# A change to a kernel

A Trainium2 kernel in raw Bass. Each change is traced through the code before it is run; then its result is given, and at the end why.

## The inputs

From the reference program:

~~~python
D_MODEL = 1024
BATCH = 1
SEQ = 256
DEPTH = 2
N_HEADS = 8
HEAD_DIM = D_MODEL // N_HEADS
ROT_DIM = HEAD_DIM // 4
ROPE_THETA = 500000.0
D_FF = ((8 * D_MODEL // 3 + 255) // 256) * 256
MOBA_BLOCK = 256
MOBA_TOPK = 3
MOBA_Q_CHUNK = 64
SB_Q_BLOCK = 128
N_A_LAYERS = DEPTH // 2
N_B_LAYERS = DEPTH - N_A_LAYERS
DEEPNORM_ALPHA = (2.0 * DEPTH) ** 0.25
DEEPNORM_BETA = (8.0 * DEPTH) ** -0.25
LN_EPS = 1e-5
N_SUB = 3
NEG_INF = -1e30
kernel_name = 'yoco_moba_stickbreak_macaron_deepnorm_adaln'
_drawn_inputs = setup_inputs
def setup_inputs(seed: int = 0) -> dict:
    key = jax.random.key(seed)
    ks = jax.random.split(key, 14)
    d, f = D_MODEL, D_FF
    nrm = jax.random.normal
    return {
        'x': nrm(ks[0], (BATCH, SEQ, d), jnp.float32),
        'c': nrm(ks[1], (BATCH, d), jnp.float32),
        'w_ada': nrm(ks[2], (DEPTH, d, 3 * N_SUB * d), jnp.float32) * (0.1 * d ** -0.5),
        'b_ada': nrm(ks[3], (DEPTH, 3 * N_SUB * d), jnp.float32) * 0.01,
        'ln_g': 1.0 + 0.02 * nrm(ks[4], (DEPTH, N_SUB, d), jnp.float32),
        'ln_b': 0.02 * nrm(ks[5], (DEPTH, N_SUB, d), jnp.float32),
        'w_ffn_in': nrm(ks[6], (DEPTH, 2, d, 2 * f), jnp.float32) * d ** -0.5,
        'w_ffn_out': nrm(ks[7], (DEPTH, 2, f, d), jnp.float32) * (f ** -0.5 * DEEPNORM_BETA),
        'w_qkv_a': nrm(ks[8], (N_A_LAYERS, d, 3 * d), jnp.float32) * d ** -0.5,
        'w_q_b': nrm(ks[9], (N_B_LAYERS, d, d), jnp.float32) * d ** -0.5,
        'w_kv_ada': nrm(ks[10], (d, 2 * d), jnp.float32) * (0.1 * d ** -0.5),
        'b_kv_ada': nrm(ks[11], (2 * d,), jnp.float32) * 0.01,
        'w_kv_b': nrm(ks[12], (d, 2 * d), jnp.float32) * d ** -0.5,
        'w_o': nrm(ks[13], (DEPTH, d, d), jnp.float32) * (d ** -0.5 * DEEPNORM_BETA),
    }
def setup_inputs(seed=0):
    import zlib
    import numpy as np
    out = dict(_drawn_inputs(seed))
    spreads = {}
    factors = {'b_ada': 8.0, 'b_kv_ada': 8.0}
    for name, (base, spread) in spreads.items():
        noise = np.random.default_rng([zlib.crc32(name.encode()), seed]).standard_normal(out[name].shape)
        drawn = base * np.exp(spread * noise) if base else spread * noise
        out[name] = __import__('jax').numpy.asarray(drawn.astype(out[name].dtype))
    for name, factor in factors.items():
        out[name] = (out[name] * factor).astype(out[name].dtype)
    return out
~~~

## The kernel

This version passes the check below. Parts that the changes do not touch are left out, as marked.

~~~python
from contextlib import ExitStack
import numpy as np
import concourse.bass as bass
from concourse import mybir
F32 = mybir.dt.float32
F32R = mybir.dt.float32r
BF16 = mybir.dt.bfloat16
ACT = mybir.ActivationFunctionType
ALU = mybir.AluOpType
AX = mybir.AxisListType
P = 128
D = 1024
SEQ = 256
KT = D // P
TT = SEQ // P
HEADS = 8
DH = D // HEADS
ROT = DH // 4
DFF = 2816
STEPS = DFF // 256
# ... lines 21 to 24 left out
CH = 2048
RAW = 5
STAGED = 8
SPL = 5
MODS = 9
# ... lines 30 to 42 left out
KV = 2
ORDER = [(0, 0), (0, 1), (0, 3), (0, 4), (0, 6), (0, 7), (0, 2), (0, 5),
         (KV, 0), (KV, 1), (1, 0), (1, 1), (0, 8),
         (1, 3), (1, 4), (1, 6), (1, 7), (1, 2), (1, 5), (1, 8)]
UNITS = len(ORDER)
BIAS_AT = [{0: 0, KV: MODS, 1: MODS + 2}[layer] + j for layer, j in ORDER]
def unit(layer, j):
    return ORDER.index((layer, j))
H_OF = [(unit(0, 0), unit(0, 1), None),
# ... lines 52 to 54 left out
        (unit(1, 0), unit(1, 1), None),
        (unit(1, 3), unit(1, 4), 3),
# ... lines 57 to 65 stand in the diff
C_ALL = 768
NORM_OF_FFN = [0, 2, 3, 5]
LAST_CHUNK = [N_FFN[0] + FFN_CHUNKS - 1, N_WO[0] + 3, N_FFN[1] + FFN_CHUNKS - 1,
              N_FFN[2] + FFN_CHUNKS - 1, N_WO[1] + 3, N_FFN[3] + FFN_CHUNKS - 1]
# ... lines 70 to 75 stand in the diff
PAIRS = IN_PAIR[0] + QKV_PAIRS + IN_PAIR[1] + KV_PAIRS + IN_PAIR[2] + Q_PAIRS + IN_PAIR[3]
PROJECTIONS = QKV_PAIRS + KV_PAIRS + Q_PAIRS
# ... lines 78 to 89 stand in the diff
    USE_ORDER += [list(range(N_QKV, N_FFN[1])), list(range(N_KV, N_FFN[2])), list(range(N_Q, N_FFN[3])), []][_f]
def used(n):
    return USE_ORDER.index(n) + 1
# ... lines 93 to 100 left out
def build(nc, x, c, w_ada, b_ada, ln_g, ln_b, w_ffn_in, w_ffn_out, w_qkv_a, w_q_b,
          w_kv_ada, b_kv_ada, w_kv_b, w_o, consts, out):
    ctx = ExitStack()
    with ctx:
        def sb(name, shape, dt=F32):
            return ctx.enter_context(nc.sbuf_tensor(name, shape, dt))
        def sem(name):
            return ctx.enter_context(nc.semaphore(name))
        raw = sb("raw", [P, RAW, CH])
        w_hi = sb("w_hi", [P, SPL, CH], F32R)
        w_lo = sb("w_lo", [P, SPL, CH], F32R)
        ada = sb("ada", [P, 2, 1024])
        acc = sb("acc", [P, 1024])
        x_sb = sb("x_sb", [P, TT, D])
# ... lines 115 to 119 left out
        tmp = sb("tmp", [P, 1536])
# ... lines 121 to 124 left out
        qT = sb("qT", [P, HEADS, SEQ])
        kT = sb("kT", [P, HEADS, SEQ])
        v_sb = sb("v_sb", [P, TT, D])
        cst = sb("cst", [P, C_ALL])
        modT = sb("modT", [P, UNITS, KT])
        coef = sb("coef", [P, len(H_OF), 2, KT])
        rowsT = sb("rowsT", [P, 256])
        cond = sb("cond", [P, 8])
        total = sb("total", [P, 2 * TT])
        nmean = sb("nmean", [P, TT])
        sq = sb("sq", [P, TT])
# ... lines 136 to 141 stand in the diff
        mx = sb("mx", [P, HEADS, 2])
        nmx = sb("nmx", [P, HEADS, 2])
        rs = sb("rs", [P, HEADS, 2])
# ... lines 145 to 151 stand in the diff
        strict = cst[:, C_STRICT:C_STRICT + P]
        keep = cst[:, C_KEEP:C_KEEP + P]
# ... lines 154 to 156 left out
        silu_t = [tmp[:, 1024:1280], tmp[:, 0:256]]
        a_full = [tmp[:, 1280:1536], tmp[:, 256:512]]
# ... lines 159 to 166 left out
        psum = ctx.enter_context(nc.psum_tensor("psum", [P, 8, 512], F32))
        gu = [psum[:, 0, :], psum[:, 1, :]]
        misc = [psum[:, 2, :], psum[:, 3, :]]
        misc2 = psum[:, 2:4, :].rearrange("p b n -> p (b n)")
        y = [psum[:, 4 + i, :] for i in range(4)]
        y_tok = [psum[:, 4 + 2 * t:6 + 2 * t, :].rearrange("p b n -> p (b n)") for t in range(TT)]
        raw_in = [sem(f"raw_in{i}") for i in range(RAW)]
        w_hi_ready = sem("w_hi_ready")
# ... lines 175 to 187 stand in the diff
        c_in = sem("c_in")
        rows_in = sem("rows_in")
        set_up = sem("set_up")
        cond_ready = sem("cond_ready")
# ... lines 192 to 194 left out
        turned = sem("turned")
        h_act = sem("h_act")
        h_dve = sem("h_dve")
        h_hi_ready = sem("h_hi_ready")
        h_lo_ready = sem("h_lo_ready")
        coef_ready = sem("coef_ready")
        silu_ready = sem("silu_ready")
        a_ready = sem("a_ready")
        a_hi_ready = sem("a_hi_ready")
        a_lo_ready = sem("a_lo_ready")
        gate_ready = sem("gate_ready")
        first_tile = sem("first_tile")
        a_turned = sem("a_turned")
        tile_kept = sem("tile_kept")
# ... lines 209 to 240 left out
        def ada_view(w):
            return w.rearrange("(p k) n -> p k n", k=8)
        def inner_chunk(slot, w, start, half):
            to = slot.rearrange("p (k g n) -> p k g n", k=4, g=2)
            rows = rows_by_tile(w)[:, 4 * half:4 * half + 4, :]
            return [(to[:, :, g, :], rows[:, :, start + g * DFF:start + g * DFF + 256]) for g in range(2)]
        def columns_chunk(slot, w, start, half):
            to = slot.rearrange("p (k n) -> p k n", k=4)
            rows = rows_by_tile(w)[:, 4 * half:4 * half + 4, start:start + 512]
            return [(to[:, 2 * i:2 * i + 2, :], rows[:, 2 * i:2 * i + 2, :]) for i in range(2)]
        def rows_chunk(slot, w, start):
# ... lines 252 to 262 stand in the diff
            return w_hi[:, SPLIT[n][0], :]
# ... lines 264 to 266 left out
        def _(sp):
# ... lines 268 to 275 stand in the diff
                w_in, w_out = w_ffn_in[f // 2, f % 2], w_ffn_out[f // 2, f % 2]
# ... lines 277 to 283 stand in the diff
                    if f == 0 and s == 2:
                        sp.dma_start(cst[:, P:], consts[:, P:]).then_inc(cst_in, 16)
                o = out_chunk(f, STEPS - 1)
                load(o, rows_chunk(slot_of(o), w_out, DFF - 256))
            def load_pairs(pairs, w, starts):
                for n, start in zip(pairs, starts):
                    for half in range(2):
                        load(n + half, columns_chunk(slot_of(n + half), w, start, half))
            def load_wo(layer):
                for j in range(4):
# ... lines 294 to 311 stand in the diff
            load_ffn(1)
            load_pairs(KV_PAIRS, w_kv_b, (D, 0, 512, D + 512))
# ... lines 314 to 317 left out
            for t in range(TT):
                for half in range(2):
                    sp.wait_ge(x_ready, 2 * 5 + 2 * t + half + 1)
                    cols = slice(half * (D // 2), (half + 1) * (D // 2))
                    sp.dma_start(out[0, t * P:(t + 1) * P, cols], x_sb[:, t, cols]).then_inc(out_done, 16)
            sp.wait_ge(out_done, 64)
        @block.gpsimd
        def _(pool):
            def load_unit(u):
# ... lines 327 to 336 left out
                for row in range(8):
                    pool.wait_ge(acc_steps, 8 * u + row - 1)
                    pool.dma_start(ada[:, row % 2, :], ada_view(w)[:, row, j * D:(j + 1) * D])\
                        .then_inc(ada_in[row % 2], 16)
            for u in range(STAGED // 4, UNITS):
                load_unit(u)
        def inner_part(s, t, low):
# ... lines 344 to 354 stand in the diff
                bank, at = y[2 * (1 - t) + pair % 2], (k % 2 + 2 * (pair // 2)) * P
            else:
                bank, at = ((misc + y[0:2]) if t == 0 else (y[2:4] + misc))[pair], (k % 2) * P
# ... lines 358 to 364 left out
        def step_count(f, s, t):
            return 2 * STEPS * f + 2 * s + t + 1
        def wait_tile(engine, n, t):
# ... lines 368 to 374 stand in the diff
                act.wait_ge(raw_in[n % RAW], 32 * (n // RAW + 1))
                if SPLIT[n][1] is not None:
                    act.wait_ge(w_used, used(SPLIT[n][1]))
# ... lines 378 to 397 stand in the diff
                    split_hi(n + 3 * s + 3)
                    silu(f, s, 1)
# ... lines 400 to 413 left out
                if f < 3:
                    split_hi(n + 3 * s + 4)
                keep_gate(NORM_OF_FFN[f])
# ... lines 417 to 423 stand in the diff
                                                accum_out=modT[:, bass.ds(u, 1), k:k + 1].rearrange("p a k -> p (a k)"))
                last.then_inc(mod_ready, 1)
            def load_ln_rows(i):
                if i:
                    act.wait_ge(x_ready, 2 * i)
# ... lines 429 to 440 stand in the diff
                last.then_inc(h_act, 1)
            def h_hi(i, t, pair):
# ... lines 443 to 453 stand in the diff
                                     accum_out=sq[:, t:t + 1]).then_inc(sq_ready, 1)
# ... lines 455 to 474 left out
            def keep_tile(n, t):
                wait_tile(act, n, t)
                nc.scalar.activation(q_tok[t], gu[t], ACT.Copy).then_inc(tile_kept, 1)
            def keep_heads(n, t, side, group, scale=1.0):
                act.wait_ge(tile_turned, tile_count(TURNED, n, t))
# ... lines 480 to 486 left out
            for block_, row, b, first, rows in ((0, 0, b_ada[0], 0, 72), (0, 72, b_kv_ada, 0, 8),
                                                (1, 0, b_kv_ada, 8, 8), (1, 8, b_ada[1], 0, 72)):
                act.dma_start(tmp[row:row + rows, (2 + block_) * P:(3 + block_) * P],
                              b.rearrange("(k p) -> k p", p=P)[first:first + rows, :]).then_inc(rows_in, 16)
            act.wait_ge(c_in, 16)
# ... lines 492 to 502 stand in the diff
            q0, k0, q1, k1, v0, v1 = QKV_PAIRS
# ... lines 504 to 511 left out
            def keep_probT(h):
                act.wait_ge(probT_ready, h + 1)
                nc.scalar.activation(qT[:, h, :], y[2 + h % 2][:, 0:SEQ], ACT.Copy)
                nc.scalar.activation(kT[:, h, 0:P], y[2 + h % 2][:, SEQ:384], ACT.Copy).then_inc(probT_kept, 1)
# ... lines 516 to 660 left out
        def _(dve):
            steps = [0]
            def own(instruction):
                steps[0] += 1
                instruction.then_inc(dve_step, 1)
                dve.wait_ge(dve_step, steps[0])
            def split_lo(n):
# ... lines 668 to 701 stand in the diff
                a, b = coef[:, i, 0, :], coef[:, i, 1, :]
                both = modT[:, shift:scale + 1, :]
                own(nc.vector.tensor_tensor(both, both, biasT[:, BIAS_AT[shift]:BIAS_AT[scale] + 1, :], ALU.add))
                if norm_i is None:
                    nc.vector.tensor_copy(b, modT[:, shift, :])
                    nc.vector.tensor_scalar_add(a, modT[:, scale, :], 1.0).then_inc(coef_ready, 1)
                    return
                g_t = lnT[:, 0, norm_i * KT:(norm_i + 1) * KT]
                b_t = lnT[:, 1, norm_i * KT:(norm_i + 1) * KT]
                own(nc.vector.scalar_tensor_tensor(out=b, in0=modT[:, scale, :], scalar=1.0, in1=b_t,
                                                   op0=ALU.add, op1=ALU.mult))
                own(nc.vector.tensor_tensor(b, b, modT[:, shift, :], ALU.add))
                nc.vector.scalar_tensor_tensor(out=a, in0=modT[:, scale, :], scalar=1.0, in1=g_t,
# ... lines 715 to 724 stand in the diff
                def quarter(s, t):
                    at = 2 * s + t - 1
# ... lines 727 to 743 stand in the diff
                        x_shifted(norm_before, s - 2)
                    quarter(s, 0)
# ... lines 746 to 761 left out
                inner(f, s, 1)
                if f < 3:
# ... lines 764 to 786 stand in the diff
                else:
                    dve.wait_ge(y_ready, 3 * i + 2 * t + half + 1)
                cols = slice(half * (D // 2), (half + 1) * (D // 2))
# ... lines 790 to 793 left out
            def mean(t):
                nc.vector.tensor_scalar(nmean[:, t:t + 1], total[:, 2 * t:2 * t + 1], total[:, 2 * t + 1:2 * t + 2],
                                        -1.0 / D, ALU.add, ALU.mult).then_inc(mean_ready, 1)
# ... lines 797 to 803 left out
            def x_scaled(i, t):
                dve.wait_ge(ln_row_in, 32 * (i + 1))
                dve.wait_ge(xn_ready, 4 * i + 2 * t + 2)
                nc.vector.tensor_tensor(x_sb[:, t, :], z[:, t, :], g_row[:, :], ALU.mult).then_inc(x_scaled_done, 1)
# ... lines 808 to 823 left out
            def last_norm(i):
# ... lines 825 to 827 left out
                def scaled(t):
# ... lines 829 to 831 left out
                    for half in range(2):
                        cols = slice(half * (D // 2), (half + 1) * (D // 2))
                        nc.vector.scalar_tensor_tensor(out=x_sb[:, t, cols], in0=x_sb[:, t, cols],
                                                       scalar=rstd[:, t:t + 1], in1=b_row[:, cols],
                                                       op0=ALU.mult, op1=ALU.add).then_inc(x_ready, 1)
# ... lines 837 to 850 left out
            def keep_yT(layer, h):
# ... lines 852 to 878 stand in the diff
            q0, k0, q1, k1, v0, v1 = QKV_PAIRS
            def rope(pair, t):
                dve.wait_ge(tile_kept, tile_count(PROJECTIONS, pair, t))
# ... lines 882 to 884 left out
                wide = [P, 4, ROT]
# ... lines 886 to 1027 left out
        def _(pe):
            def three(dst, stat, mov, start, stop):
                (s_hi, s_lo), (m_hi, m_lo) = stat, mov
                nc.tensor.matmul(dst, s_hi, m_hi, start=start, stop=False)
# ... lines 1032 to 1038 stand in the diff
                return hi_of(n)[:, at:at + 512], lo_of(n)[:, at:at + 512]
            def h_tok(k, t):
                return hT_hi[:, k, t * P:(t + 1) * P], hT_lo[:, k, t * P:(t + 1) * P]
            def turn_normed(i, t):
                for half in range(2):
                    pe.wait_ge(xn_ready, 4 * i + 2 * t + half + 1)
                    for k in range(4 * half, 4 * half + 4):
                        last = nc.tensor.transpose(turn_place(H_AFTER_NORM[i], t, k), z[:, t, k * P:(k + 1) * P], ident)
                    last.then_inc(turned, 1)
            def turn_x(i, t):
# ... lines 1049 to 1059 stand in the diff
                for half in range(2):
                    last = nc.tensor.matmul(misc[half], neg_ones[:, :], acc[:, half * 512:(half + 1) * 512],
                                            start=True, stop=True)
                last.then_inc(unit_out, 1)
            def stay_busy(times):
                for _ in range(times):
                    nc.tensor.matmul(gu[0], zeros[:, 0:P], zeros[:, :], start=True, stop=True)
            def wide(n, t, h=None, between=(None, None)):
                at_k, other = between
                for k in range(KT):
                    if k == at_k:
                        other()
                    if k % 4 == 0:
# ... lines 1073 to 1084 stand in the diff
                        hi, lo = operand(j, t)
                        m, dst = w_rows(n, j, half), y[2 * t + half]
                        nc.tensor.matmul(dst, hi, m[0], start=first and j == 0, stop=False)
                        nc.tensor.matmul(dst, hi, m[1], start=False, stop=False)
                        end = nc.tensor.matmul(dst, lo, m[0], start=False, stop=last and j == 1)
                return end
            def last_rows(chunks, operands, ready, i, between=None):
                for half in range(2):
                    for c in (1, 2):
                        if half == 0:
                            pe.wait_ge(w_lo_ready, chunks[c] + 1)
# ... lines 1096 to 1106 left out
                for c in range(3):
                    add_rows(chunks[c], operands[c], 1, (1,), last=c == 2).then_inc(w_used, 1)
            def lead(n, i):
                wide(n, 0, H_AFTER_NORM[i], between=(6, lambda: turn_normed(i, 1)))
# ... lines 1111 to 1117 stand in the diff
            def inner_done(f, s, t):
# ... lines 1119 to 1133 stand in the diff
                    if first_unit is not None and s % 2 == 1 and 1 < s < STEPS - 1:
                        pe.wait_ge(mod_ready, kept(first_unit + (s - 1) // 2 - 1))
# ... lines 1136 to 1143 left out
                    pe.wait_ge(w_lo_ready, o + 1)
# ... lines 1145 to 1184 left out
            def output_rows(layer, j, tiles=(0, 1)):
                pe.wait_ge(yT_lo_ready, HEADS * layer + 2 * j + 2)
                pe.wait_ge(w_lo_ready, N_WO[layer] + j + 1)
                for t in tiles:
                    end = add_rows(N_WO[layer] + j, heads_pair(j), t, first=j == 0)
                if t == 1:
                    end.then_inc(w_used, 1)
# ... lines 1192 to 1195 left out
            pe.wait_ge(cst_in, 16)
            pe.wait_ge(rows_in, 96)
            for r in range(2):
                last = nc.tensor.transpose(misc[1][:, 48 * r:48 * r + 48], tmp[0:48, r * P:(r + 1) * P],
                                           ident[0:48, 0:48])
            for block_ in range(2):
                last = nc.tensor.transpose(misc[1][:, 96 + 80 * block_:176 + 80 * block_],
# ... lines 1203 to 1219 stand in the diff
                if h >= 2:
                    pe.wait_ge(exp_done, h - 1)
# ... lines 1222 to 1226 left out
            def turn_probs(h):
# ... lines 1228 to 1233 left out
                last.then_inc(probT_ready, 1)
# ... lines 1235 to 1350 left out
    row, col = np.arange(P)[:, None], np.arange(P)[None, :]
# ... lines 1352 to 1357 left out
    half = ROT // 2
# ... lines 1359 to 1361 left out
        for at in (ROT * t, ROT * t + half):
# ... lines 1363 to 1381 left out
~~~

## The check

Each version is built for the chip and then run in the instruction-level simulator with its race detector on. The run must end, and the outputs must be finite and agree with the reference within bounds. A version can fail by a data race, a semaphore race, a deadlock, NaN or inf, wrong values, a read of memory that it has not written, or a refusal by the build. The simulator fills memory that was never written with NaN and refuses most reads of bytes that still belong to an earlier tile.

## Change 1, to the kernel above

~~~diff
--- before.py
+++ after.py
@@ -57,9 +57,9 @@
         (unit(1, 6), unit(1, 7), 4)]
 GATE_OF = [unit(0, 2), unit(0, 5), unit(0, 8), unit(1, 2), unit(1, 5), unit(1, 8)]
 def kept(u):
-    return sum(v not in GATE_OF for v in range(u + 1))
+    return sum(v not in GATE_OF for v in range(2, u + 1))
 FIRST_UNIT = [unit(0, 3), unit(KV, 0), unit(1, 3), None]
-START_PRODUCTS = (24, 24)
+START_PRODUCTS = (12, 10, 12, 10)
 GATE_W = [0.5, 1.0, 0.5, 0.5, 1.0, 0.5]
 C_ID, C_TRI, C_CAUSAL, C_STRICT, C_KEEP, C_COS, C_SIN = (
     0, 128, 256, 384, 512, 640, 704)
@@ -70,6 +70,7 @@
 H_OF_FFN = [0, 2, 4, 6]
 H_AFTER_NORM = [1, 2, 3, 5, 6]
 IN_PAIR = [[N_FFN[f] + (3 * s - 1 if s else 0) for s in range(STEPS)] for f in range(4)]
+IN_PAIR[0][1] = 1
 QKV_PAIRS = [N_QKV + 2 * i for i in range(6)]
 KV_PAIRS = [N_KV + 2 * i for i in range(4)]
 Q_PAIRS = [N_Q + 2 * i for i in range(2)]
@@ -78,12 +79,17 @@
 TURNED = QKV_PAIRS[:4] + KV_PAIRS[1:3] + Q_PAIRS
 def tile_count(pairs, n, t):
     return 2 * pairs.index(n) + t + 1
+def half_of(n, half):
+    return n + (2 if n < 2 else 1) * half
 def out_chunk(f, s):
     return N_FFN[f] + (3 * s + 4 if s < STEPS - 1 else FFN_CHUNKS - 1)
 USE_ORDER = []
 for _f in range(4):
     for _s in range(STEPS):
-        USE_ORDER += [IN_PAIR[_f][_s], IN_PAIR[_f][_s] + 1]
+        if _f == 0 and _s < 2:
+            USE_ORDER += [2 * _s, 2 * _s + 1]
+        else:
+            USE_ORDER += [IN_PAIR[_f][_s], IN_PAIR[_f][_s] + 1]
         if 1 <= _s <= STEPS - 3:
             USE_ORDER.append(out_chunk(_f, _s - 1))
     USE_ORDER += [out_chunk(_f, STEPS - 3 + i) for i in range(3)]
@@ -136,6 +142,7 @@
         sd = sb("sd", [P, TT])
         rstd = sb("rstd", [P, TT])
         neg_ones = sb("neg_ones", [P, P])
+        one = sb("one", [P, 1])
         zeros = sb("zeros", [P, 512], BF16)
         masks = sb("masks", [P, 3, P], BF16)
         eps_t = sb("eps_t", [P, 1])
@@ -145,7 +152,7 @@
         rinv = sb("rinv", [P, HEADS, 2])
         lnT = rowsT[:, 0:96].rearrange("p (r n) -> p r n", r=2)
         biasT = rowsT[:, 96:256].rearrange("p (u k) -> p u k", k=KT)
-        acc0 = tmp[:, 512:1536]
+        acc0 = tmp[:, 1024:1536]
         ident = cst[:, C_ID:C_ID + P]
         tri = cst[:, C_TRI:C_TRI + P]
         causal = cst[:, C_CAUSAL:C_CAUSAL + P]
@@ -175,13 +182,14 @@
         w_lo_ready = sem("w_lo_ready")
         w_used = sem("w_used")
         ada_in = [sem(f"ada_in{i}") for i in range(2)]
-        staged_in = [sem(f"staged_in{i}") for i in range(STAGED + 1)]
+        staged_in = [sem(f"staged_in{i}") for i in range(STAGED + 2)]
+        staged_used = sem("staged_used")
+        start_sums = sem("start_sums")
         bias_in = sem("bias_in")
         gate_cleared = sem("gate_cleared")
         acc_steps = sem("acc_steps")
         unit_out = sem("unit_out")
         mod_ready = sem("mod_ready")
-        second_half_kept = sem("second_half_kept")
         masks_ready = sem("masks_ready")
         cst_in = sem("cst_in")
         x_in = sem("x_in")
@@ -252,11 +260,8 @@
             to = slot.rearrange("p (j n) -> p j n", j=2)
             return [(to[:, j:j + 1, :], rows_by_tile(w[start + j * P:start + (j + 1) * P, :])) for j in range(2)]
         def staged(m):
-            if m < 3:
-                return (qT, kT, v_sb)[m][:, :, :].rearrange("p a n -> p (a n)").rearrange("p (k n) -> p k n", k=2)
-            if m < 7:
-                return raw[:, m - 2, :].rearrange("p (k n) -> p k n", k=2)
-            return ada[:, :, :]
+            place = (qT, kT, v_sb)[m % 4][:, :, :].rearrange("p a n -> p (a n)") if m % 4 < 3 else raw[:, 4, :]
+            return place.rearrange("p (r n) -> p r n", r=4)
         def slot_of(n):
             return raw[:, n % RAW, :]
         def hi_of(n):
@@ -268,8 +273,8 @@
             def load(n, parts):
                 if n >= RAW:
                     sp.wait_ge(w_lo_ready, n - RAW + 1)
-                elif n >= 1:
-                    sp.wait_ge(acc_steps, 2 * (n + 2) + 2)
+                elif n == 4:
+                    sp.wait_ge(acc_steps, 16)
                 for dst, src in parts:
                     sp.dma_start(dst, src).then_inc(raw_in[n % RAW], 16)
             def load_ffn(f):
@@ -277,7 +282,8 @@
                 for s in range(STEPS):
                     n = IN_PAIR[f][s]
                     for half in range(2):
-                        load(n + half, inner_chunk(slot_of(n + half), w_in, 256 * s, half))
+                        if n > 1:
+                            load(n + half, inner_chunk(slot_of(n + half), w_in, 256 * s, half))
                     if s:
                         o = out_chunk(f, s - 1)
                         load(o, rows_chunk(slot_of(o), w_out, 256 * (s - 1)))
@@ -294,18 +300,37 @@
                     n = N_WO[layer] + j
                     load(n, rows_chunk(slot_of(n), w_o[layer], 256 * j))
             sp.dma_start(cond[:, :], c.rearrange("a (p k) -> p (a k)", k=8)).then_inc(c_in, 16)
-            for m in range(STAGED):
-                dst = staged(m)
-                src = ada_view(w_ada[0])[:, 2 * (m % 4):2 * (m % 4) + 2, D * (m // 4):D * (m // 4 + 1)]
-                if m < STAGED - 1:
-                    sp.dma_start(dst, src).then_inc(staged_in[m], 16)
+            def load_staged(m):
+                unit_, rows, cols = m // 2 % 2, 4 * (m % 2), m // 4
+                src = ada_view(w_ada[0])[:, rows:rows + 4, D * unit_ + 512 * cols:D * unit_ + 512 * cols + 512]
+                if m == 7:
+                    sp.wait_ge(acc_steps, 4)
+                elif m >= 4:
+                    sp.wait_ge(staged_used, m - 3)
+                if m % 4 < 3:
+                    sp.dma_start(staged(m), src).then_inc(staged_in[m], 16)
                 else:
-                    sp.dma_start(dst[:, 0, :], src[:, 0, :]).then_inc(staged_in[m], 16)
-                    sp.dma_start(dst[:, 1, :], src[:, 1, :]).then_inc(staged_in[m + 1], 16)
-                if m == 3:
-                    sp.dma_start(cst[:, 0:P], consts[:, 0:P]).then_inc(cst_in, 16)
-            for t in range(TT):
+                    sp.dma_start(staged(m)[:, 0:2, :], src[:, 0:2, :]).then_inc(staged_in[m], 16)
+                    sp.dma_start(staged(m)[:, 2:4, :], src[:, 2:4, :]).then_inc(staged_in[8 + m // 4], 16)
+            def load_first(n):
+                load(n, inner_chunk(slot_of(n), w_ffn_in[0, 0], 256 * (n % 2), n // 2))
+            def load_x(t):
                 sp.dma_start(x_sb[:, t, :], x[0, t * P:(t + 1) * P, :]).then_inc(x_in, 16)
+            load_staged(0)
+            load_staged(1)
+            sp.dma_start(cst[:, 0:P], consts[:, 0:P]).then_inc(cst_in, 16)
+            load_x(0)
+            load_first(0)
+            load_staged(2)
+            load_x(1)
+            load_staged(3)
+            load_first(1)
+            load_staged(4)
+            load_staged(5)
+            load_staged(6)
+            load_first(2)
+            load_staged(7)
+            load_first(3)
             load_ffn(0)
             load_pairs(QKV_PAIRS, w_qkv_a[0], (0, D, 512, D + 512, 2 * D, 2 * D + 512))
             load_wo(0)
@@ -344,11 +369,19 @@
             if (s, t) == (STEPS - 1, 1):
                 return a_end[:, low, :, :]
             return (a_lo if low else a_hi)[:, s % 2, :, t * P:(t + 1) * P]
-        def inner_bank(s, t):
-            bank = misc[t] if s < STEPS - 1 else gu[t]
+        def step_bank(f, s, t):
+            return misc[t] if (f, s) == (0, 1) else gu[t]
+        def inner_bank(f, s, t):
+            bank = gu[t] if s == STEPS - 1 or (f, s) == (0, 0) else misc[t]
             return bank[:, 0:256].rearrange("p (j n) -> p j n", j=2)
+        def turned_count(i, t, half):
+            return 4 * i + 2 * (1 - t if i == 4 else t) + half + 1
         def modulated(i, t, half):
-            return 4 * i + 2 * (1 - t if i == 4 else t) + half + 1
+            return 2 * half + t + 1 if i == 0 else turned_count(i, t, half)
+        def split_count(i, t, pair):
+            return 4 * (pair // 2) + 2 * t + pair % 2 + 1 if i == 0 else 8 * i + 4 * t + pair + 1
+        def coef_count(i, half):
+            return half + 1 if i == 0 else i + 2
         def turn_place(i, t, k):
             pair = k // 2
             if i in (0, 4):
@@ -368,7 +401,7 @@
             if t == 0:
                 engine.wait_ge(first_tile, PAIRS.index(n) + 1)
             else:
-                engine.wait_ge(w_used, used(n + 1))
+                engine.wait_ge(w_used, used(half_of(n, 1)))
         @block.scalar
         def _(act):
             def split_hi(n):
@@ -378,20 +411,32 @@
                 nc.scalar.activation(hi_of(n), slot_of(n), ACT.Copy).then_inc(w_hi_ready, 1)
             def silu(f, s, t):
                 wait_tile(act, IN_PAIR[f][s], t)
-                nc.scalar.activation(silu_t[t], gu[t][:, 0:256], ACT.Silu).then_inc(silu_ready, 1)
+                nc.scalar.activation(silu_t[t], step_bank(f, s, t)[:, 0:256], ACT.Silu).then_inc(silu_ready, 1)
             def inner_hi(f, s, t):
                 act.wait_ge(a_turned, step_count(f, s, t))
-                nc.scalar.activation(inner_part(s, t, 0), inner_bank(s, t), ACT.Copy).then_inc(a_hi_ready, 1)
+                nc.scalar.activation(inner_part(s, t, 0), inner_bank(f, s, t), ACT.Copy).then_inc(a_hi_ready, 1)
             def ffn(f):
                 first_unit, n = FIRST_UNIT[f], N_FFN[f]
-                if f in (0, 2):
-                    split_hi(n + 2)
-                silu(f, 0, 0)
-                split_hi(n + 3)
-                silu(f, 0, 1)
-                inner_hi(f, 0, 0)
-                split_hi(n + 4)
-                for s in range(1, STEPS - 1):
+                if f == 0:
+                    silu(f, 0, 0)
+                    silu(f, 0, 1)
+                    split_hi(n + 4)
+                    silu(f, 1, 0)
+                    inner_hi(f, 0, 0)
+                    silu(f, 1, 1)
+                    inner_hi(f, 0, 1)
+                    inner_hi(f, 1, 0)
+                    for c in range(5, 8):
+                        split_hi(n + c)
+                else:
+                    if f == 2:
+                        split_hi(n + 2)
+                    silu(f, 0, 0)
+                    split_hi(n + 3)
+                    silu(f, 0, 1)
+                    inner_hi(f, 0, 0)
+                    split_hi(n + 4)
+                for s in range(2 if f == 0 else 1, STEPS - 1):
                     split_hi(n + 3 * s + 2)
                     silu(f, s, 0)
                     inner_hi(f, s - 1, 1)
@@ -417,7 +462,7 @@
                 inner_hi(f, s, 1)
                 nc.scalar.preload_act_table(ACT.Sqrt)
             def keep_unit(u, tiles=KT):
-                act.wait_ge(unit_out, u + 1)
+                act.wait_ge(unit_out, u - 1)
                 for k in range(tiles):
                     src = misc[k // 4][:, (k % 4) * P:(k % 4 + 1) * P]
                     last = nc.scalar.activation(src, src, ACT.Copy,
@@ -429,12 +474,12 @@
                 act.dma_start(g_row[:, :], ln_g[i // 3, i % 3, :].partition_broadcast(P)).then_inc(ln_row_in, 16)
                 act.dma_start(b_row[:, :], ln_b[i // 3, i % 3, :].partition_broadcast(P)).then_inc(ln_row_in, 16)
             def keep_gate(i):
-                act.wait_ge(unit_out, GATE_OF[i] + 1)
+                act.wait_ge(unit_out, GATE_OF[i] - 1)
                 nc.scalar.activation(gate[:, :], misc2, ACT.Copy, scale=-GATE_W[i], bias=GATE_W[i])\
                   .then_inc(gate_ready, 1)
             def h_pair(i, t, half):
-                act.wait_ge(turned, modulated(i, t, half))
-                act.wait_ge(coef_ready, i + 1)
+                act.wait_ge(turned, turned_count(i, t, half))
+                act.wait_ge(coef_ready, coef_count(i, half))
                 for k in (4 * half, 4 * half + 1):
                     last = nc.scalar.activation(h_fulls[t][:, k, :], turn_place(i, t, k),
                                                 ACT.Identity, scale=coef[:, i, 0, k:k + 1], bias=coef[:, i, 1, k:k + 1])
@@ -443,11 +488,13 @@
                 act.wait_ge(h_dve if pair % 2 else h_act, modulated(i, t, pair // 2))
                 nc.scalar.activation(hT_hi[:, 2 * pair:2 * pair + 2, t * P:(t + 1) * P],
                                      h_fulls[t][:, 2 * pair:2 * pair + 2, :], ACT.Copy).then_inc(h_hi_ready, 1)
+            def h_half(i, t, half):
+                h_pair(i, t, half)
+                h_hi(i, t, 2 * half)
+                h_hi(i, t, 2 * half + 1)
             def h_tile(i, t):
                 for half in range(2):
-                    h_pair(i, t, half)
-                    h_hi(i, t, 2 * half)
-                    h_hi(i, t, 2 * half + 1)
+                    h_half(i, t, half)
             def deviation(i, t):
                 act.wait_ge(mean_ready, 2 * i + t + 1)
                 nc.scalar.activation(y_tok[t], z[:, t, :], ACT.Square, bias=nmean[:, t:t + 1],
@@ -492,11 +539,14 @@
             nc.scalar.activation(cond[:, :], cond[:, :], ACT.Silu).then_inc(cond_ready, 1)
             act.wait_ge(rows_turned, 1)
             nc.scalar.activation(rowsT[:, :], misc[1][:, 0:256], ACT.Copy).then_inc(rows_ready, 1)
-            keep_unit(0, KT // 2)
-            keep_unit(1, KT // 2)
-            for t in range(TT):
-                h_tile(0, t)
-                split_hi(t)
+            split_hi(0)
+            for half in range(2):
+                for t in range(TT):
+                    h_half(0, t, half)
+                if half == 0:
+                    split_hi(1)
+                    split_hi(2)
+            split_hi(3)
             ffn(0)
             norm(0, ACT.Exp, N_QKV + 2)
             n = N_QKV
@@ -668,34 +718,46 @@
                 dve.wait_ge(w_hi_ready, n + 1)
                 nc.vector.tensor_tensor(lo_of(n), slot_of(n), hi_of(n).bitcast(F32), ALU.subtract)\
                   .then_inc(w_lo_ready, 1)
+            def start_rows(m, sums, first):
+                dve.wait_ge(staged_in[m], 16)
+                for r in range(4):
+                    if m % 4 == 3 and r == 2:
+                        dve.wait_ge(staged_in[8 + m // 4], 16)
+                    row = 4 * (m % 2) + r
+                    factor, src = cond[:, row:row + 1], staged(m)[:, r, :]
+                    if first and r == 0:
+                        nc.vector.tensor_scalar(sums, src, factor, None, ALU.mult).then_inc(acc_steps, 1)
+                        continue
+                    dve.wait_ge(acc_steps, {3: 0, 5: 4, 6: 8, 7: 12}[m] + r)
+                    nc.vector.scalar_tensor_tensor(out=sums, in0=src, scalar=factor, in1=sums,
+                                                   op0=ALU.mult, op1=ALU.add).then_inc(acc_steps, 1)
             def accumulate(u, q):
-                sums = acc[:, :]
-                if u < STAGED // 4:
-                    src = staged(4 * u + q)
-                    dve.wait_ge(staged_in[4 * u + q], 16)
-                    if u == 0:
-                        sums = acc0
-                else:
-                    src = ada
-                    if q == 0:
-                        dve.wait_ge(unit_out, u)
+                if q == 0:
+                    if u == 2:
+                        dve.wait_ge(start_sums, 2)
+                    else:
+                        dve.wait_ge(unit_out, u - 2)
                 for r in range(2):
-                    if u >= STAGED // 4:
-                        dve.wait_ge(ada_in[r], 64 * (u - STAGED // 4) + 16 * q + 16)
-                    if 4 * u + q == STAGED - 1 and r == 1:
-                        dve.wait_ge(staged_in[STAGED], 16)
+                    dve.wait_ge(ada_in[r], 64 * (u - 2) + 16 * q + 16)
                     factor = cond[:, 2 * q + r:2 * q + r + 1]
                     if q == 0 and r == 0:
                         if u not in GATE_OF:
-                            nc.vector.tensor_scalar(sums, src[:, r, :], factor, None, ALU.mult).then_inc(acc_steps, 1)
+                            nc.vector.tensor_scalar(acc[:, :], ada[:, r, :], factor, None, ALU.mult)\
+                              .then_inc(acc_steps, 1)
                             continue
                         dve.wait_ge(bias_in, 16 * GATE_OF.index(u) + 16)
                         base = gate[:, :]
                     else:
                         dve.wait_ge(acc_steps, 8 * u + 2 * q + r)
-                        base = sums
-                    nc.vector.scalar_tensor_tensor(out=sums, in0=src[:, r, :], scalar=factor, in1=base,
+                        base = acc[:, :]
+                    nc.vector.scalar_tensor_tensor(out=acc[:, :], in0=ada[:, r, :], scalar=factor, in1=base,
                                                    op0=ALU.mult, op1=ALU.add).then_inc(acc_steps, 1)
+            def start_coefficients(half):
+                dve.wait_ge(start_sums, half + 1)
+                cols, sums = slice(4 * half, 4 * half + 4), misc[0] if half == 0 else y[2]
+                nc.vector.tensor_tensor(coef[:, 0, 1, cols], sums[:, 0:4], biasT[:, BIAS_AT[0], cols], ALU.add)
+                nc.vector.tensor_tensor(coef[:, 0, 0, cols], sums[:, 8:12], coef[:, 0, 0, cols], ALU.add)\
+                  .then_inc(coef_ready, 1)
             def coefficients(i):
                 shift, scale, norm_i = H_OF[i]
                 dve.wait_ge(mod_ready, kept(scale))
@@ -715,10 +777,10 @@
                                                op0=ALU.add, op1=ALU.mult).then_inc(coef_ready, 1)
             def inner(f, s, t):
                 dve.wait_ge(silu_ready, step_count(f, s, t))
-                nc.vector.tensor_tensor(a_full[t], gu[t][:, 256:512], silu_t[t], ALU.mult).then_inc(a_ready, 1)
+                nc.vector.tensor_tensor(a_full[t], step_bank(f, s, t)[:, 256:512], silu_t[t], ALU.mult).then_inc(a_ready, 1)
             def inner_lo(f, s, t):
                 dve.wait_ge(a_hi_ready, step_count(f, s, t))
-                nc.vector.tensor_tensor(inner_part(s, t, 1), inner_bank(s, t), inner_part(s, t, 0).bitcast(F32),
+                nc.vector.tensor_tensor(inner_part(s, t, 1), inner_bank(f, s, t), inner_part(s, t, 0).bitcast(F32),
                                         ALU.subtract).then_inc(a_lo_ready, 1)
             def ffn(f, operands, norm_before=None):
                 n, i, first_unit = N_FFN[f], NORM_OF_FFN[f], FIRST_UNIT[f]
@@ -727,17 +789,33 @@
                     u = GATE_OF[i] if at >= 16 else None if first_unit is None else first_unit + at // 4
                     if u is not None and 0 <= at < 20:
                         accumulate(u, at % 4)
-                split_lo(n + 2)
-                inner(f, 0, 0)
-                split_lo(n + 3)
-                inner(f, 0, 1)
-                inner_lo(f, 0, 0)
-                if norm_before is not None:
-                    x_scaled(norm_before, 0)
-                    x_scaled(norm_before, 1)
-                quarter(0, 1)
-                split_lo(n + 4)
-                for s in range(1, STEPS - 1):
+                if f == 0:
+                    inner(f, 0, 0)
+                    inner(f, 0, 1)
+                    split_lo(n + 4)
+                    inner(f, 1, 0)
+                    inner_lo(f, 0, 0)
+                    quarter(0, 1)
+                    inner(f, 1, 1)
+                    inner_lo(f, 0, 1)
+                    inner_lo(f, 1, 0)
+                    split_lo(n + 5)
+                    quarter(1, 0)
+                    split_lo(n + 6)
+                    quarter(1, 1)
+                    split_lo(n + 7)
+                else:
+                    split_lo(n + 2)
+                    inner(f, 0, 0)
+                    split_lo(n + 3)
+                    inner(f, 0, 1)
+                    inner_lo(f, 0, 0)
+                    if norm_before is not None:
+                        x_scaled(norm_before, 0)
+                        x_scaled(norm_before, 1)
+                    quarter(0, 1)
+                    split_lo(n + 4)
+                for s in range(2 if f == 0 else 1, STEPS - 1):
                     split_lo(n + 3 * s + 2)
                     inner(f, s, 0)
                     if s in (2, 3) and norm_before is not None:
@@ -764,23 +842,25 @@
                     split_lo(n + 3 * s + 4)
                 inner_lo(f, s, 1)
             def h_pair(i, t, half):
-                dve.wait_ge(turned, modulated(i, t, half))
-                dve.wait_ge(coef_ready, i + 1)
+                dve.wait_ge(turned, turned_count(i, t, half))
+                dve.wait_ge(coef_ready, coef_count(i, half))
                 for k in (4 * half + 2, 4 * half + 3):
                     last = nc.vector.tensor_scalar(h_fulls[t][:, k, :], turn_place(i, t, k),
                                                    coef[:, i, 0, k:k + 1], coef[:, i, 1, k:k + 1], ALU.mult, ALU.add)
                 last.then_inc(h_dve, 1)
             def h_lo(i, t, pair):
-                dve.wait_ge(h_hi_ready, 8 * i + 4 * t + pair + 1)
+                dve.wait_ge(h_hi_ready, split_count(i, t, pair))
                 at = hT_hi[:, 2 * pair:2 * pair + 2, t * P:(t + 1) * P]
                 nc.vector.tensor_tensor(hT_lo[:, 2 * pair:2 * pair + 2, t * P:(t + 1) * P],
                                         h_fulls[t][:, 2 * pair:2 * pair + 2, :], at.bitcast(F32),
                                         ALU.subtract).then_inc(h_lo_ready, 1)
+            def h_half(i, t, half):
+                h_pair(i, t, half)
+                h_lo(i, t, 2 * half)
+                h_lo(i, t, 2 * half + 1)
             def h_tile(i, t):
                 for half in range(2):
-                    h_pair(i, t, half)
-                    h_lo(i, t, 2 * half)
-                    h_lo(i, t, 2 * half + 1)
+                    h_half(i, t, half)
             def residual(i, t, half):
                 if (t, half) == (1, 1):
                     dve.wait_ge(w_used, used(LAST_CHUNK[i]))
@@ -852,27 +932,27 @@
                 dve.wait_ge(yT_hi_ready, HEADS * layer + h + 1)
                 nc.vector.tensor_tensor(yT_part(h, 1), value_bank(layer, h), yT_part(h, 0).bitcast(F32),
                                         ALU.subtract).then_inc(yT_lo_ready, 1)
-            def keep_second_half(u):
-                dve.wait_ge(unit_out, u + 1)
-                nc.vector.reduce_sum(modT[:, u, KT // 2:KT], misc[1].rearrange("p (k n) -> p k n", n=P), AX.X)\
-                  .then_inc(second_half_kept, 1)
             nc.vector.memset(eps_t[:, :], EPS)
             nc.vector.memset(neg_ones[:, :], -1.0)
+            nc.vector.memset(one[:, :], 1.0)
             nc.vector.memset(zeros[:, :], 0.0).then_inc(set_up, 1)
             dve.wait_ge(cond_ready, 1)
-            for u in range(2):
-                for q in range(4):
-                    accumulate(u, q)
-                    if u == 1 and q == 0:
-                        keep_second_half(0)
-            keep_second_half(1)
             dve.wait_ge(rows_ready, 1)
-            dve.wait_ge(second_half_kept, 2)
-            coefficients(0)
-            h_tile(0, 0)
+            own(nc.vector.tensor_scalar_add(coef[:, 0, 0, :], biasT[:, BIAS_AT[1], :], 1.0))
             split_lo(0)
-            h_tile(0, 1)
+            start_rows(3, acc[:, 0:512], True)
+            start_coefficients(0)
+            for t in range(TT):
+                h_half(0, t, 0)
             split_lo(1)
+            start_rows(5, acc0, True)
+            start_rows(6, acc[:, 512:1024], True)
+            start_rows(7, acc[:, 512:1024], False)
+            split_lo(2)
+            start_coefficients(1)
+            for t in range(TT):
+                h_half(0, t, 1)
+            split_lo(3)
             ffn(0, (1,))
             norm(0)
             n = N_QKV
@@ -1032,7 +1112,7 @@
                 nc.tensor.matmul(dst, s_hi, m_lo, start=False, stop=False)
                 return nc.tensor.matmul(dst, s_lo, m_hi, start=False, stop=stop)
             def w_half(n, k):
-                m, at = n + k // 4, (k % 4) * 512
+                m, at = half_of(n, k // 4), (k % 4) * 512
                 return hi_of(m)[:, at:at + 512], lo_of(m)[:, at:at + 512]
             def w_rows(n, j, half):
                 at = j * 1024 + half * 512
@@ -1049,11 +1129,11 @@
                 for k in range(KT):
                     last = nc.tensor.transpose(turn_place(i, t, k), x_sb[:, t, k * P:(k + 1) * P], ident)
                 last.then_inc(turned, 2)
-            def turn_unit(u, sums=acc):
+            def turn_unit(u):
                 pe.wait_ge(acc_steps, 8 * u + 8)
                 for k in range(KT):
                     last = nc.tensor.transpose(misc[k // 4][:, (k % 4) * P:(k % 4 + 1) * P],
-                                               sums[:, k * P:(k + 1) * P], ident)
+                                               acc[:, k * P:(k + 1) * P], ident)
                 last.then_inc(unit_out, 1)
             def spread_gate(i):
                 pe.wait_ge(acc_steps, 8 * GATE_OF[i] + 8)
@@ -1073,12 +1153,41 @@
                         pe.wait_ge(w_lo_ready, n + k // 4 + 1)
                     if k % 2 == 0:
                         if h is not None:
-                            pe.wait_ge(h_lo_ready, 8 * h + 4 * t + k // 2 + 1)
+                            pe.wait_ge(h_lo_ready, split_count(h, t, k // 2))
                     last = three(gu[t], h_tok(k, t), w_half(n, k), k == 0, k == KT - 1)
                     if t == 1 and k % 4 == 3:
                         last.then_inc(w_used, 1)
                 if t == 0:
                     last.then_inc(first_tile, 1)
+            def half_tile(s, t, half):
+                n = IN_PAIR[0][s]
+                pe.wait_ge(w_lo_ready, half_of(n, half) + 1)
+                for k in range(4 * half, 4 * half + 4):
+                    if k % 2 == 0:
+                        pe.wait_ge(h_lo_ready, split_count(0, t, k // 2))
+                    last = three(step_bank(0, s, t), h_tok(k, t), w_half(n, k), k == 0, k == KT - 1)
+                if t == 1:
+                    last.then_inc(w_used, 1)
+                elif half == 1:
+                    last.then_inc(first_tile, 1)
+            def sum_staged(m, dst, first):
+                pe.wait_ge(staged_in[m], 16)
+                for r in range(4):
+                    row = 4 * (m % 2) + r
+                    for k in range(4):
+                        last = nc.tensor.matmul(dst[:, k:k + 1], staged(m)[:, r, k * P:(k + 1) * P],
+                                                cond[:, row:row + 1], start=first and r == 0 and k == 0, stop=True,
+                                                skip_group_check=True)
+                last.then_inc(staged_used, 1)
+            def sum_start(sums, dst):
+                for k in range(4):
+                    last = nc.tensor.matmul(dst[:, k:k + 1], sums[:, k * P:(k + 1) * P], one[:, :],
+                                            start=False, stop=True, skip_group_check=True)
+                return last
+            def add_nothing(times):
+                for _ in range(times):
+                    nc.tensor.matmul(misc[1], zeros[:, 0:P], zeros[:, :], start=False, stop=False,
+                                     skip_group_check=True)
             def add_rows(n, operand, t, halves=(0, 1), first=False, last=False):
                 for half in halves:
                     for j in range(2):
@@ -1111,7 +1220,7 @@
             def turn_inner(f, s, t):
                 pe.wait_ge(a_ready, step_count(f, s, t))
                 for j in range(2):
-                    last = nc.tensor.transpose(inner_bank(s, t)[:, j, :], a_full[t][:, j * P:(j + 1) * P], ident)
+                    last = nc.tensor.transpose(inner_bank(f, s, t)[:, j, :], a_full[t][:, j * P:(j + 1) * P], ident)
                 last.then_inc(a_turned, 1)
             def inner(s):
                 return lambda j, t: (inner_part(s, t, 0)[:, j, :], inner_part(s, t, 1)[:, j, :])
@@ -1119,15 +1228,30 @@
                 pe.wait_ge(a_lo_ready, step_count(f, s, t))
             def ffn(f, norm_before=None):
                 first_unit, h, pairs = FIRST_UNIT[f], H_OF_FFN[f], IN_PAIR[f]
-                if norm_before is None:
-                    wide(pairs[0], 0, h)
+                if f == 0:
+                    for t in range(TT):
+                        half_tile(0, t, 1)
+                    half_tile(1, 0, 1)
+                    turn_inner(f, 0, 0)
+                    half_tile(1, 1, 1)
+                    turn_inner(f, 0, 1)
+                    turn_inner(f, 1, 0)
+                    o = out_chunk(f, 0)
+                    pe.wait_ge(w_lo_ready, o + 1)
+                    inner_done(f, 0, 0)
+                    add_rows(o, inner(0), 0, first=True)
+                    inner_done(f, 0, 1)
+                    add_rows(o, inner(0), 1, first=True).then_inc(w_used, 1)
                 else:
-                    lead(pairs[0], norm_before)
-                if f == 2:
-                    pe.wait_ge(tile_kept, tile_count(PROJECTIONS, KV_PAIRS[3], 1))
-                wide(pairs[0], 1, h)
-                turn_inner(f, 0, 0)
-                for s in range(1, STEPS):
+                    if norm_before is None:
+                        wide(pairs[0], 0, h)
+                    else:
+                        lead(pairs[0], norm_before)
+                    if f == 2:
+                        pe.wait_ge(tile_kept, tile_count(PROJECTIONS, KV_PAIRS[3], 1))
+                    wide(pairs[0], 1, h)
+                    turn_inner(f, 0, 0)
+                for s in range(2 if f == 0 else 1, STEPS):
                     last = s == STEPS - 1
                     pe.wait_ge(a_ready, step_count(f, s - 1, 0))
                     wide(pairs[s], 0)
@@ -1203,17 +1327,31 @@
                                            tmp[0:80, (2 + block_) * P:(3 + block_) * P], ident[0:80, 0:80])
             last.then_inc(rows_turned, 1)
             pe.wait_ge(rows_ready, 1)
-            turn_unit(0, acc0)
+            pe.wait_ge(cond_ready, 1)
+            sum_staged(0, misc[0][:, 0:4], True)
+            sum_staged(1, misc[0][:, 0:4], False)
+            pe.wait_ge(x_in, 16)
+            turn_x(0, 0)
             stay_busy(START_PRODUCTS[0])
-            pe.wait_ge(mod_ready, 1)
-            pe.wait_ge(second_half_kept, 1)
-            turn_unit(1)
+            sum_staged(2, misc[0][:, 8:12], False)
             pe.wait_ge(x_in, 16 * TT)
-            turn_x(0, 0)
             turn_x(0, 1)
             stay_busy(START_PRODUCTS[1])
-            pe.wait_ge(mod_ready, 2)
-            pe.wait_ge(second_half_kept, 2)
+            pe.wait_ge(acc_steps, 4)
+            sum_start(acc, misc[0][:, 8:12]).then_inc(start_sums, 1)
+            stay_busy(START_PRODUCTS[3])
+            for t in range(TT):
+                half_tile(0, t, 0)
+            sum_staged(4, y[2][:, 0:4], True)
+            pe.wait_ge(coef_ready, 1)
+            for t in range(TT):
+                half_tile(1, t, 0)
+            pe.wait_ge(acc_steps, 8)
+            sum_start(acc0, y[2][:, 0:4])
+            add_nothing(START_PRODUCTS[2])
+            pe.wait_ge(acc_steps, 16)
+            sum_start(acc[:, 512:1024], y[2][:, 8:12]).then_inc(start_sums, 1)
+            add_nothing(START_PRODUCTS[3])
             ffn(0)
             def scores(h):
                 pe.wait_ge(head_kept, 4 * (h // 4) + 4)
~~~

### Trace

1. The diff, in order.
- `kept` counts from unit 2. `START_PRODUCTS` has four entries. `IN_PAIR[0][1] = 1`, and `half_of` pairs chunks 0 and 2, and 1 and 3. `USE_ORDER` for ffn 0 starts 0, 1, 2, 3, 4.
- New `one` [P,1]. `acc0` becomes `tmp[:, 1024:1536]`.
- Semaphores: `staged_in` has 10, `staged_used` and `start_sums` are new, `second_half_kept` is gone.
- `staged(m)` uses qT, kT, v_sb and raw slot 4, twice each.
- SP issues staged, x and first chunks interleaved.
- Bank helpers `step_bank`, `inner_bank` and count helpers for h 0 change.
- ACT, DVE and PE get new prologues for `ffn(0)`. Units 0 and 1 are summed by PE matmuls into misc[0] and y[2], with DVE partial sums.
- PE start: `turn_x(0, 0)` now comes after `pe.wait_ge(x_in, 16)`.

2. `acc_steps`. `start_rows` 3, 5, 6 and 7 each increment four times: 1..4, 5..8, 9..12, 13..16. Their waits start at 0, 4, 8 and 12 plus r. Unit 2 then needs `8 * 2 + 2 * q + r`, starting at 16, and the pool row 0 needs 15. The counts match.

3. Staging reuse. m=4 (qT) waits `staged_used` 1, after `sum_staged(0)`. m=5 waits 2 and m=6 waits 3, after `sum_staged(2)`. m=7 in raw slot 4 waits `acc_steps` 4, after all four rows of m=3. Chunk 4 waits 16, after m=7. Each half of m=3 and m=7 has its own semaphore: `staged_in[m]` and `staged_in[8 + m // 4]`. Closed.

4. PSUM sums. `sum_staged(0)` starts only at r=0, k=0, which clears bank 2. Columns 1..3 and 8..11 then find clear bits and overwrite, as the Trainium skill's PSUM page states. The later adds find set bits. `sum_staged(4)` starts in y[2], where tile 0's x sits at columns 0..127 for k=0. `half_tile(0, t, 0)` has waited `h_lo_ready` 1..4, which follows both engines' reads of k=0..3. Columns 256..511 keep their data. `half_tile(1, 0, 0)` starts misc[0] only after `coef_ready` 1, set after DVE read the sums. `add_nothing` adds zero to misc[1], whose bits `half_tile(1, 1, 0)` set. Closed.

5. Chunk counts. PE increments `w_used` for chunks 0, 1, 2, 3, 4 in that order, matching `USE_ORDER`. `wait_tile(n=0, t=1)` needs `used(2)` = 3 and n=1 needs `used(3)` = 4. `first_tile` reaches 1 at `half_tile(0, 0, 1)` and 2 at `half_tile(1, 0, 1)`. `unit_out` starts at 1 for unit 2, and `keep_unit` waits u-1 = 1. All agree. `h_half` order gives `split_count` 1,2 (t=0), 3,4 (t=1), then 5..8. Agrees.

6. x loads. SP issues `load_x(0)`, then `load_first(0)`, `load_staged(2)` and `load_x(1)`. `load(0, ...)` has neither n >= RAW nor n == 4, so no wait. `load_staged(2)` has m < 4, so no wait. Both x loads therefore are in flight together, and each does `.then_inc(x_in, 16)`. PE does `pe.wait_ge(x_in, 16)` and then reads `x_sb[:, 0, :]`. Can 16 be reached without load 0 complete? The Trainium skill's DMA page says a DMA's semaphore counts up to 16 independent engines, that completion is not FIFO per issuing engine, and that two DMAs in flight on one semaphore can fill each other's count. So the increments of `load_x(1)` can meet the wait meant for `load_x(0)`. The removed code waited only `16 * TT` before either transpose. Is there an earlier wait on PE that implies load 0? `staged_in[0]`, `staged_in[1]`, `cond_ready` and `rows_ready` concern other DMAs. Nothing closes it. This is a semaphore race, with an unordered read of `x_sb` behind it.

7. Do other new waits share that fault? `cst_in` 16 is followed by a second DMA only at s == 2, after `w_lo_ready` gates it. `raw_in` counts 32 for both parts of a chunk. `staged_in` is one DMA each. Only `x_in` is affected.

8. `silu_t[0]` and `a_full[0]` in the new prologue. ACT: `silu(f, 0, 0)`, `silu(f, 0, 1)`, `split_hi(n + 4)`, `silu(f, 1, 0)`. The last waits `first_tile` 2 only and writes `tmp[:, 1024:1280]`. DVE's `inner(f, 0, 0)` reads the same bytes. What orders that read before the write? PE reaches `first_tile` 2 in `half_tile(1, 0, 1)`, which waits `w_lo_ready` 4 and `h_lo_ready`, both earlier on DVE than `inner(0,0,0)`. `a_ready` 1 is waited for only in `turn_inner(f, 0, 0)`, after it. `split_hi(4)` waits on the load and at most on `w_used`. The old loop had `pe.wait_ge(a_ready, step_count(f, s - 1, 0))` before `wide(pairs[s], 0)`, and the new prologue does not. So this pair is unordered too.

9. `a_full[0]`: DVE `inner(f, 1, 0)` waits `silu_ready` 3 and overwrites it. PE's `turn_inner(f, 0, 0)`, which reads it, comes after the increment that releases `silu(f, 1, 0)`. This is unordered as well. Tile 1 has the same shape: `turn_inner(f, 0, 1)` follows `half_tile(1, 1, 1)`, which releases `silu(f, 1, 1)`.

10. `one` is set on DVE before `acc_steps` reaches 4, and `sum_start` waits for that. `acc0` is read by PE before `start_sums` 2, and `silu(0,0,0)` writes those bytes only later. Both close.

11. Weighing. The version has two independent faults. The `x_in` wait is met at the start of the kernel, before any ffn step, and its two increments are unordered on every schedule. The `silu_t` and `a_full` reuse is a data race met later, in ffn 0, and is the second candidate if the detector treats DMAs of one queue as ordered. The forecast is failure, first by the semaphore race on `x_in`.

Verdict before the run: it fails with a semaphore race (chance of passing: 6 in 100).

### Result

The version failed with a semaphore race.

~~~text
SemaphoreRace: PE (I-4347) waits for semaphore $129 x_in >= 16, which can be met by SP (I-56) (incremented it to 16) and also by SP (I-60) (incremented it to 32): on hardware the wait may pass after either.
~~~

## Trying a fix

Step 6 found this fault: PE's `x_in >= 16` can be met by SP's I-56 or I-60, the two x loads. One semaphore per tile separates them. Steps 8 and 9 name the `tmp` reuse; running `inner_hi` before the next `silu` orders it through `a_turned`.

~~~diff
--- before.py
+++ after.py
@@ -193,5 +193,5 @@
         masks_ready = sem("masks_ready")
         cst_in = sem("cst_in")
-        x_in = sem("x_in")
+        x_in = [sem(f"x_in{t}") for t in range(TT)]
         c_in = sem("c_in")
         rows_in = sem("rows_in")
@@ -316,5 +316,5 @@
                 load(n, inner_chunk(slot_of(n), w_ffn_in[0, 0], 256 * (n % 2), n // 2))
             def load_x(t):
-                sp.dma_start(x_sb[:, t, :], x[0, t * P:(t + 1) * P, :]).then_inc(x_in, 16)
+                sp.dma_start(x_sb[:, t, :], x[0, t * P:(t + 1) * P, :]).then_inc(x_in[t], 16)
             load_staged(0)
             load_staged(1)
@@ -422,8 +422,8 @@
                     silu(f, 0, 1)
                     split_hi(n + 4)
+                    inner_hi(f, 0, 0)
                     silu(f, 1, 0)
-                    inner_hi(f, 0, 0)
+                    inner_hi(f, 0, 1)
                     silu(f, 1, 1)
-                    inner_hi(f, 0, 1)
                     inner_hi(f, 1, 0)
                     for c in range(5, 8):
@@ -1331,9 +1331,9 @@
             sum_staged(0, misc[0][:, 0:4], True)
             sum_staged(1, misc[0][:, 0:4], False)
-            pe.wait_ge(x_in, 16)
+            pe.wait_ge(x_in[0], 16)
             turn_x(0, 0)
             stay_busy(START_PRODUCTS[0])
             sum_staged(2, misc[0][:, 8:12], False)
-            pe.wait_ge(x_in, 16 * TT)
+            pe.wait_ge(x_in[1], 16)
             turn_x(0, 1)
             stay_busy(START_PRODUCTS[1])
~~~

Each x wait now has one DMA behind it. `a_turned` 1 and 2 follow the reads of `silu_t` and `a_full`, so step 1's writes come after them; no count changes, and PE reaches both transposes without needing step 1's `silu`, so no cycle forms. The risks are a use of `x_in` in a left-out line, likely absent, and another fault hidden in the new prologue. A pass is more likely than not. Chance of passing: 77 in 100.

The patched version passed the check.

The run confirms that the patched version passes; it was not run on a chip. A semaphore per tile cures the named race and keeps the early `turn_x(0, 0)`. The swap closes both `tmp` reuses, but no run tested it alone. It gives up an overlap: to reuse `silu_t[t]`, `silu(f, 1, t)` needs only `a_ready`, and it now also waits for the transposes. `a_turned` waits before DVE's `inner(f, 1, t)` plus `a_ready` waits on ACT would keep it.

## Why change 1 failed

For a wait for at least a count, an increment that the wait does not count is safe when it is ordered after the wait, or after the increments counted; with equal DMA increments, as here, it races when it is ordered after neither. The increment of `load_x(1)` is ordered after neither, because SP issues that load without waiting for `load_x(0)` or for PE; the Trainium skill's DMA page, which step 6 cites, explains why issue order on one engine does not order the completions. Before the change PE waited for `16 * TT` ahead of both transposes, which only both full loads give. A chip would be exposed too: 16 can be a mixture of both loads, so `turn_x(0, 0)` may transpose rows that have not landed. No chip run shows how often.

The trace in hindsight. The forecast before the first run was right, and step 6 decided it.

Step 4's conclusion on `misc[1]` stands: `half_tile(1, 1, 0)`, whose `k == 0` product has `start`, set its bits.

Steps 8 and 9 name a second fault, reuse of `silu_t` and `a_full`, which the message does not reach. The patched version does not have it: each `inner_hi(f, 0, t)` now comes before `silu(f, 1, t)` and waits for `a_turned`. That fault alone was not run.

To carry over. When a wait for the sum of several DMAs on one semaphore is split into earlier partial waits, check that each increment which the partial wait does not count is ordered after that wait or after the increments that it counts, or give each DMA its own semaphore.
